# A change to a kernel

A Trainium2 kernel in raw Bass. Each change is traced through the code before it is run; then its result is given, and at the end why.

## The inputs

From the reference program:

~~~python
D_MODEL = 1024
BATCH = 1
SEQ = 512
DEPTH = 1
GLA_HEADS = 4
GLA_DK = 128
GLA_DV = 256
GLA_GATE_RANK = 16
GLA_GATE_NORM = 16.0
GLA_CHUNK = 64
SWA_HEADS = 16
SWA_KV_HEADS = 4
SWA_HEAD_DIM = 64
SWA_WINDOW = 128
SWA_BLOCK = 128
ROPE_THETA = 500000.0
ROPE_DIM = SWA_HEAD_DIM // 4
PEER_HEADS = 8
PEER_NKEYS = 128
PEER_EXPERTS = PEER_NKEYS * PEER_NKEYS
PEER_QDIM = 256
PEER_TOPK = 16
PEER_TOKEN_BLOCK = 128
NORM_EPS = 1e-6
GLA_KW = GLA_HEADS * GLA_DK
GLA_VW = GLA_HEADS * GLA_DV
SWA_QW = SWA_HEADS * SWA_HEAD_DIM
SWA_KVW = SWA_KV_HEADS * SWA_HEAD_DIM
IN_SPLITS = (GLA_KW, GLA_KW, GLA_VW, GLA_VW, GLA_GATE_RANK, SWA_QW, SWA_KVW, SWA_KVW, D_MODEL, D_MODEL)
IN_WIDTH = sum(IN_SPLITS)
IN_SPLIT_POINTS = tuple(int(v) for v in np.cumsum(IN_SPLITS)[:-1])
N_HEADS_A = 8
HEAD_DIM_A = 64
ROPE_DIM_A = HEAD_DIM_A // 4
NOPE_DIM_A = HEAD_DIM_A - ROPE_DIM_A
KV_RANK = 128
IDX_HEADS = 8
IDX_DIM = 32
IDX_ROPE_DIM = IDX_DIM // 4
TOPK_MAX = 256
N_HEADS_B = 8
def setup_inputs(seed=0):
    out = dict(first_inputs(seed))
    for name, value in second_inputs(seed + 1).items():
        if name != "x":
            out[name + "_2"] = value
    return out
def setup_inputs(seed=0):
    import zlib
    import numpy as np
    out = dict(_drawn_inputs(seed))
    spreads = {}
    factors = {'norm_mix_g': 3.385,
     'b_gk': 3.519,
     'gla_norm_g': 6.246,
     'q_norm_g': 8.0,
     'k_norm_g': 8.0,
     'attn_sinks': 64.0,
     'norm_ffn_g': 8.0,
     'w_peer_q': 3.375,
     'peer_sub_keys': 3.372,
     'peer_u': 3.667,
     'peer_v': 3.343,
     'g_mix_2': 3.458,
     'g_kv_2': 28.946,
     'g_out_a_2': 64.0,
     'g_out_b_2': 64.0,
     'g_ffn_2': 37.198}
    for name, (base, spread) in spreads.items():
        noise = np.random.default_rng([zlib.crc32(name.encode()), seed]).standard_normal(out[name].shape)
        drawn = base * np.exp(spread * noise) if base else spread * noise
        out[name] = jnp.asarray(drawn.astype(out[name].dtype))
    for name, factor in factors.items():
        out[name] = (out[name] * factor).astype(out[name].dtype)
    return out
~~~

## The kernel

This version passes the check below. Parts that the changes do not touch are left out, as marked.

~~~python
from contextlib import ExitStack
import numpy as np
import concourse.bass as bass
from concourse import mybir
F32 = mybir.dt.float32
F32R = mybir.dt.float32r
I32 = mybir.dt.int32
U32 = mybir.dt.uint32
ALU = mybir.AluOpType
ACT = mybir.ActivationFunctionType
AX = mybir.AxisListType
T, D = 512, 1024
NB = T // 128
NC = D // 128
EPS = 1e-6
NEG = -1e30
GONE = -3e38
# ... lines 18 to 20 left out
R = 2
UNIT = 2048
def const_table():
    p = np.arange(128)
    cols, at = [], {}
    def add(name, a):
        a = np.asarray(a, np.float32).reshape(128, -1)
        at[name] = (sum(c.shape[1] for c in cols), a.shape[1])
# ... lines 29 to 51 left out
class Tok:
    def __init__(self, sem=None, value=None):
        self.sem, self.value, self.used = sem, value, False
class Queue:
    def __init__(self, sem):
        self.sem, self.items, self.last, self.pending = sem, [], None, []
    def __call__(self, emit, *waits, chain=True):
        waits = [w for w in flat(waits) if w is not None]
        if chain and self.last is not None:
            waits.append(self.last)
# ... lines 62 to 65 left out
        tok = Tok(self.sem)
        self.items.append((emit, waits, tok))
        self.last = tok
        return tok
    def number(self):
        n = 0
        for _, _, tok in self.items:
            if tok.sem is self.sem and tok.used:
                n += 1
                tok.value = n
    def play(self, eng):
        seen = {}
        for emit, waits, tok in self.items:
            need = {}
            for w in waits:
                k = id(w.sem)
                if w.value > need.get(k, (None, 0))[1]:
                    need[k] = (w.sem, w.value)
# ... lines 84 to 88 left out
            if tok.sem is not self.sem:
                ins.then_inc(tok.sem, 16)
            elif tok.used:
                ins.then_inc(self.sem, 1)
def flat(x):
    for y in x:
        if isinstance(y, (list, tuple)):
# ... lines 96 to 102 stand in the diff
        ncst = sum(n for _, n in at.values())
        cst = ctx.enter_context(nc.sbuf_tensor("cst", [128, ncst], F32))
        Xt = ctx.enter_context(nc.sbuf_tensor("xres", [128, NB * D], F32))
        Hh = ctx.enter_context(nc.sbuf_tensor("ht_hi", [128, NC * T], F32R))
# ... lines 107 to 115 stand in the diff
        V = Queue(sem("s_dve"))
        G = Queue(sem("s_pool"))
        S = Queue(sem("s_sp"))
        engines = [P, A, V, G]
        def c(name):
            o, n = at[name]
            return cst[:, o:o + n]
        X = Xt[:, :].rearrange("p (b d) -> p b d", b=NB)
        HTh = Hh[:, :].rearrange("p (c t) -> p c t", c=NC)
        HTl = Hl[:, :].rearrange("p (c t) -> p c t", c=NC)
        ident = c("ident")
        one = c("one")
        dma_count = {}
        def dma(s, dst, src, *waits):
            dma_count[id(s)] = dma_count.get(id(s), 0) + 16
            tok = Tok(s, dma_count[id(s)])
            waits = [w for w in flat(waits) if w is not None]
            for w in waits:
                w.used = True
            S.items.append((lambda e: e.dma_start(dst, src), waits, tok))
            return tok
        def barrier(*more):
            toks = [e.last for e in engines if e.last is not None] + [m for m in flat(more)]
            for e in engines:
                e.pending = e.pending + toks
            return toks
        def at_(o, n):
            assert o + n <= SCR
            return scr[:, o:o + n]
        bank_free = [[] for _ in range(8)]
        bank_at = [0]
        def bank():
            b = bank_at[0] % 8
            bank_at[0] += 1
            free = bank_free[b]
            bank_free[b] = []
            return b, PSt[:, b * 512:(b + 1) * 512], free
        slot_sem = [sem(f"s_slot{i}") for i in range(R)]
        slot_free = [[] for _ in range(R)]
        slot_n = [0]
        def load(*pieces):
            i = slot_n[0] % R
            slot_n[0] += 1
            view = ring[:, i * UNIT:(i + 1) * UNIT]
            toks = [dma(slot_sem[i], dst(view), src, slot_free[i] if k == 0 else [])
                    for k, (dst, src) in enumerate(pieces)]
            slot_free[i] = []
            return i, view, toks
        part_free = [[] for _ in range(2)]
        part_n = [0]
        def split(n, *pieces):
# ... lines 167 to 172 left out
            t2 = V(lambda e: e.tensor_tensor(lo, raw[:, 0:n], hi.bitcast(F32), ALU.subtract), tl, t1, part_free[k],
# ... lines 174 to 184 left out
        def take():
            while len(ahead) < 2 and plan:
                n, pieces = plan.pop(0)
                ahead.append(split(n, *pieces))
            return ahead.pop(0)
# ... lines 190 to 192 left out
        def evac_parts(hi, lo, src, *waits):
            t1 = A(lambda e: e.activation(hi, src, ACT.Copy), *waits, chain=False)
            t2 = V(lambda e: e.tensor_tensor(lo, src, hi.bitcast(F32), ALU.subtract), *waits, t1, chain=False)
            return [t1, t2]
        def wcols(w, a, n, o=0, width=None):
            wd = width or n
            return (lambda v: v[:, 0:NC * wd].rearrange("p (c n) -> p c n", c=NC)[:, :, o:o + n],
                    w.rearrange("(c p) n -> p c n", p=128)[:, :, a:a + n])
        s_cst = sem("s_cst")
        t_cst = dma(s_cst, cst[:, :], inp["cst"])
        s_x = sem("s_x")
        t_x = dma(s_x, X, inp["x"].rearrange("o (b p) d -> p (o b) d", p=128))
        small_n = [0]
        def small(dst, src, *waits):
            small_n[0] += 1
            return dma(sem(f"s_small{small_n[0]}"), dst, src, *waits)
        def bcast(dst, row, *waits):
            return small(dst, row.partition_broadcast(128), *waits)
# ... lines 211 to 215 left out
        def evac(dst, src, *waits):
            evac_i[0] += 1
            if evac_i[0] % 2:
                return A(lambda e: e.activation(dst, src, ACT.Copy), *waits, chain=False)
            return V(lambda e: e.tensor_copy(dst, src), *waits, chain=False)
# ... lines 221 to 224 left out
        def transposes(src, dst, n, *waits, parted=False):
# ... lines 226 to 238 left out
        def matmuls(ps, pairs, *waits):
            n = len(pairs)
            for i, (l, r) in enumerate(pairs):
                t = P(lambda e, i=i, l=l, r=r: e.matmul(ps, l, r, start=(i == 0), stop=(i == n - 1)),
                      waits if i == 0 else [], chain=False)
            return t
        def norm_T(gain, shift, o, *waits):
# ... lines 246 to 248 left out
            for b in range(NB):
                t = A(lambda e, b=b: e.activation(hb[b % 2], X[:, b, :], ACT.Square, accum_out=ss[:, b:b + 1]), waits)
# ... lines 251 to 264 left out
        def three(lh, ll, rh, rl):
            return [(lh, rh), (lh, rl), (ll, rh)]
# ... lines 267 to 271 left out
        def rows_major(wv, n, blk, th, tw):
            b, ps, free = bank()
            tk = slice(blk * 128, (blk + 1) * 128)
# ... lines 275 to 277 left out
        def cview(v, n):
            return v[:, 0:NC * n].rearrange("p (c n) -> p c n", c=NC)
        def bc(ap, shape):
            return ap.broadcast_to(shape)
        def softmax_T(SS, H, L, PT, mrow, nrow, den, sink, es, t_in):
# ... lines 283 to 287 left out
            for h in range(H):
                t2 = A(lambda e, h=h: e.activation(SS[:, h, :], SS[:, h, :], ACT.Exp, bias=nrow[:, h:h + 1],
                                                   accum_out=den[:, h:h + 1]), t, chain=False)
            if sink is not None:
                t2 = A(lambda e: e.activation(es, es, ACT.Exp), t)
# ... lines 293 to 307 left out
        def log_sigmoid(z, t1, dst, *waits):
            t = A(lambda e: e.activation(t1, z, ACT.Abs), waits)
# ... lines 310 to 314 left out
        def dump(name, ap, *waits):
            if dbg is not None and name in dbg:
                shp = [s for s in ap.shape]
                o = nc.dram_tensor("dbg_" + name, shp, F32, kind="ExternalOutput").ap()
                s = sem("s_dbg_" + name)
                finish.append(dma(s, o, ap, [e.last for e in engines], waits))
                return True
        OAT_O, OBT_O = SCR - 4096, SCR - 8192
        w1, w2 = inp["w_in"], inp["w_in_2"]
        def plan_experts(ut, vt):
            def up_unit(u):
                planned(UNIT, (lambda v: v, ut[u]))
# ... lines 327 to 337 stand in the diff
        plan_cols(w1, 3088, 14)
        plan_cols(inp["w_peer_q"].rearrange("o a b -> (o a) b"), 0, 8)
        plan_experts(inp["peer_u"], inp["peer_v"])
        plan_cols(w2, 512, 1)
        planned(NC * 192, wcols(w2, 768, 184, 0, 192), wcols(w2, 2488, 8, 184, 192))
        plan_cols(w2, 0, 2)
        plan_cols(w2, 952, 6)
        plan_cols(inp["w_peer_q_2"].rearrange("o a b -> (o a) b"), 0, 4)
        plan_experts(inp["peer_u_2"], inp["peer_v_2"])
        def row(name):
            return inp[name] if len(inp[name].shape) == 1 else inp[name].rearrange("o d -> (o d)")
        def gla():
            gain = at_(0, D)
            t_g = bcast(gain, row("norm_mix_g"))
            th = norm_T(gain, None, D, t_x, t_g)
            bar = barrier()
# ... lines 354 to 371 left out
            for (dst, a) in ((QT, 0), (KT, 512)):
                for s in range(2):
                    i, v, tw = take_cols()
# ... lines 375 to 380 left out
            i, v, tw = take_cols(128)
# ... lines 382 to 386 left out
            for s in range(4):
                i, v, tw = take_cols()
# ... lines 389 to 497 left out
            barrier()
# ... lines 499 to 502 left out
            bar = barrier()
            dump("oat", OAT)
            return w1, th, OAT, bar
        w1, th, OAT, bar = gla()
        def sliding(w1, th, bar):
# ... lines 508 to 560 left out
            barrier()
# ... lines 562 to 597 left out
            barrier()
# ... lines 599 to 601 left out
        def join(w1, th, OAT, OBT):
# ... lines 603 to 606 left out
            for (o, wb, OT) in ((4624, "w_branch_a", OAT), (5648, "w_branch_b", OBT)):
                t_gate = [None] * NC
                for s in range(4):
                    i, v, tw = take_cols()
# ... lines 611 to 617 left out
                for s in range(4):
                    i, v, tw = load(wcols(inp[wb].rearrange("o a b -> (o a) b"), 256 * s, 256))
# ... lines 620 to 635 left out
            for s in range(4):
                i, v, tw = load(wcols(inp["w_out"].rearrange("o a b -> (o a) b"), 256 * s, 256))
                w = cview(v, 256)
                for blk in range(NB):
                    b, ps, free = bank()
                    t = matmuls(ps[:, 0:256], [(MT[:, cc, blk * 128:(blk + 1) * 128], w[:, cc, :]) for cc in range(NC)],
                                t_m, tw, free)
                    xv = X[:, blk, s * 256:(s + 1) * 256]
                    t = V(lambda e, xv=xv, ps=ps: e.tensor_tensor(xv, xv, ps[:, 0:256], ALU.add), t, chain=False)
                    bank_free[b] = [t]
                slot_free[i] = [P.last]
            bar = barrier()
# ... lines 648 to 677 stand in the diff
            t_b = bcast(mod, mod_d[3072 * part:3072 * part + 2 * D], waits)
            t_g = bcast(gb, row(g_name), waits)
            gs = mod[:, D:2 * D]
# ... lines 681 to 709 stand in the diff
            F16 = at_(o + 512, 256)
            BV = at_(o + 768, 128).rearrange("p (h k) -> p h k", h=8)
            BP = at_(o + 896, 128).bitcast(U32).rearrange("p (h k) -> p h k", h=8)
            HL = [at_(o + 1024 + 128 * r, 128) for r in range(2)]
            HF = [at_(o + 1280 + 128 * r, 128) for r in range(2)]
# ... lines 715 to 726 stand in the diff
                    for m in range(n):
# ... lines 728 to 897 stand in the diff
        th = norm_T(gs1, sh1, 0, t_mod)
        bar = barrier()
        def sparse(w2, th, bar):
            QA = at_(0, 2048).rearrange("p (b n) -> p b n", b=NB)
            KRP = at_(2048, 512).rearrange("p (b n) -> p b n", b=NB)
            IKP = at_(2560, 512).rearrange("p (b r n) -> p b r n", b=NB, r=4)
            RTMP = at_(3072, 1024)
# ... lines 905 to 915 left out
            SCO, SCW = at_(21248, 512), at_(21760, 512)
# ... lines 917 to 1000 left out
            barrier(t_wuk, t_wuv)
            for n in range(NB):
                L = 128 * (n + 1)
                SS = at_(0, 8 * L).rearrange("p (h k) -> p h k", h=8)
# ... lines 1005 to 1068 left out
            bar = barrier()
            return M2, MIX, bar
        M2, MIX, bar = sparse(w2, th, bar)
        def forgetting(w2, th, M2, MIX, bar):
# ... lines 1073 to 1097 left out
            for k, dst in enumerate((QBT, KBT)):
                for s in range(2):
                    i, v, tw = take_cols()
# ... lines 1101 to 1107 left out
            for s in range(2):
                i, v, tw = take_cols()
# ... lines 1110 to 1115 left out
            for n in range(NB):
                L = 128 * (n + 1)
                SS = at_(0, 8 * L).rearrange("p (h k) -> p h k", h=8)
# ... lines 1119 to 1140 left out
            bar = barrier()
            return bar
        bar = forgetting(w2, th, M2, MIX, bar)
        def mixed(MIX, ga1, bar):
# ... lines 1145 to 1163 left out
            for s in range(4):
                i, v, tw = load(wcols(inp["w_out_2"].rearrange("o a b -> (o a) b"), 256 * s, 256))
                w = cview(v, 256)
                for blk in range(NB):
                    b, ps, free = bank()
                    t = matmuls(ps[:, 0:256], [(MT[:, cc, blk * 128:(blk + 1) * 128], w[:, cc, :]) for cc in range(NC)],
                                t_mt, tw, free)
                    xv = X[:, blk, s * 256:(s + 1) * 256]
                    m = blk % 2
                    t = V(lambda e, ps=ps, s=s, m=m: e.tensor_tensor(TB[:, m, 0:256], ps[:, 0:256], ga1[:, s * 256:(s + 1) * 256], ALU.mult), t, t_ga1)
                    V(lambda e, xv=xv, m=m: e.tensor_tensor(xv, xv, TB[:, m, 0:256], ALU.add))
                    bank_free[b] = [t]
                slot_free[i] = [P.last]
            bar = barrier()
            dump("x3", X)
            return bar
# ... lines 1180 to 1190 stand in the diff
        for b in range(NB):
            t = A(lambda e, b=b: e.activation(at_(2048, D), X[:, b, :], ACT.Square, accum_out=ssf[:, b:b + 1]))
        t = rstd_of(ssf, D, t)
        for b in range(NB):
            V(lambda e, b=b: e.scalar_tensor_tensor(out=X[:, b, :], in0=X[:, b, :], scalar=ssf[:, b:b + 1], in1=gf,
                                                    op0=ALU.mult, op1=ALU.mult), t, t_gf, chain=False)
        s_out = sem("s_out")
        t_out = dma(s_out, out.rearrange("o (b p) d -> p (o b) d", p=128), X, barrier())
        finish.append(t_out)
        for w in finish:
# ... lines 1201 to 1207 stand in the diff
            S.play(e)
            for w in finish:
                e.wait_ge(w.sem, w.value)
        @block.scalar
        def _(e):
            A.play(e)
        @block.vector
        def _(e):
            V.play(e)
        @block.tensor
        def _(e):
            P.play(e)
        @block.gpsimd
        def _(e):
            G.play(e)
def _arrays(inputs):
    a = {k: np.asarray(v) for k, v in inputs.items()}
    table, at = const_table()
# ... lines 1226 to 1235 left out
    sent["c_2"] = np.ascontiguousarray(a["c_2"].reshape(NC, 128).T)
# ... lines 1237 to 1241 left out
    return sent, at
NAMES = ["x", "norm_mix_g", "w_in", "w_gk2", "b_gk", "gla_norm_g", "q_norm_g", "k_norm_g", "attn_sinks",
         "w_branch_a", "w_branch_b", "w_out", "norm_ffn_g", "w_peer_q", "peer_sub_keys", "peer_u", "peer_v",
         "c_2", "positions_2", "w_ada_2", "b_ada_2", "g_mix_2", "w_in_2", "g_kv_2", "w_uk_2", "w_uv_2", "b_forget_2",
         "g_out_a_2", "g_out_b_2", "w_out_2", "g_ffn_2", "w_peer_q_2", "peer_keys1_2", "peer_keys2_2", "peer_u_2",
         "peer_v_2", "g_final_2"]
def make(nc, sent, at, dbg=None):
# ... lines 1249 to 1257 stand in the diff
    sent, at = _arrays(inputs)
    nc = _bacc.Bacc("TRN2", target_bir_lowering=False, num_devices=1)
    make(nc, sent, at)
    r = _run(nc, [{f"in_{k}": v for k, v in sent.items()}], core_ids=[0])
    return r.results[0]["out_x"]
~~~

## The check

Each version is built for the chip and then run in the instruction-level simulator with its race detector on. The run must end, and the outputs must be finite and agree with the reference within bounds. A version can fail by a data race, a semaphore race, a deadlock, NaN or inf, wrong values, a read of memory that it has not written, or a refusal by the build. The simulator fills memory that was never written with NaN and refuses most reads of bytes that still belong to an earlier tile. The race detector takes semaphore waits and drains, with what follows from them, as order. Queue order serves between TensorE's matmuls and transposes, except in the row-tile case below; on another engine it does not order a compute instruction's write after an earlier compute instruction's read, whatever the distance. It also counts as data races, when nothing orders them, two engines on one PSUM bank and 32-partition quadrant, reads included; two matmuls from different row tiles of one tiling mode into one bank and quadrant; and two Pool instructions in which different Q7 cores both read or both write the same 16 partitions, the cores being counted from each operand's start partition. A wait on an engine's compute instruction covers its earlier compute instructions. Most reads of SBUF or PSUM bytes last written under another tensor's name are refused, padding included.

## Change 1, to the kernel above

~~~diff
--- before.py
+++ after.py
@@ -96,7 +96,7 @@
             yield from flat(y)
         else:
             yield y
-def build(nc, inp, out, at, gbuf, mod_d, dbg=None):
+def build(nc, inp, out, at, gbuf, hbuf, mod_d, dbg=None):
     with ExitStack() as ctx:
         def sem(name):
             return ctx.enter_context(nc.semaphore(name))
@@ -107,9 +107,8 @@
         Hl = ctx.enter_context(nc.sbuf_tensor("ht_lo", [128, NC * T], F32R))
         ring = ctx.enter_context(nc.sbuf_tensor("ring", [128, R * UNIT], F32))
         parts = ctx.enter_context(nc.sbuf_tensor("parts", [128, 2 * 2 * UNIT], F32R))
-        SCR = 26000
-        phase = ExitStack()
-        scr = phase.enter_context(nc.sbuf_tensor("scr1", [128, SCR], F32))
+        SCR = 26112
+        scr = ctx.enter_context(nc.sbuf_tensor("scr", [128, SCR], F32))
         PSt = ctx.enter_context(nc.psum_tensor("ps", [128, 8 * 512], F32))
         P = Queue(sem("s_pe"))
         A = Queue(sem("s_act"))
@@ -327,11 +326,10 @@
             def down_unit(u):
                 planned(UNIT, (lambda v: v.rearrange("p (j n) -> p j n", j=2),
                                vt.rearrange("o (p j) n -> p (o j) n", j=128)[:, 2 * u:2 * u + 2, :]))
-            up_unit(0)
-            for u in range(1, 64):
+            for u in range(64):
                 up_unit(u)
-                down_unit(u - 1)
-            down_unit(63)
+            for u in range(64):
+                down_unit(u)
         plan_cols(w1, 0, 4)
         plan_cols(w1, 3072, 1, 128)
         plan_cols(w1, 1024, 8)
@@ -648,30 +646,45 @@
             dump("x1", X)
             return bar
         bar = join(w1, th, OAT, OBT)
-        def modulation(o, bar):
-            ct = at_(o, 8)
-            bd = [at_(o + 8 + 512 * k, 512) for k in range(2)]
-            md = [at_(o + 1032 + 512 * k, 512) for k in range(2)]
+        s_mw, s_mb, s_md = [[sem(f"s_{n}{k}") for k in range(2)] for n in ("mw", "mb", "md")]
+        def modulation(o, o_c, bar):
+            ct = at_(o_c, 8)
+            mw = [at_(o + 1024 * k, 1024).rearrange("p (c n) -> p c n", c=NC) for k in range(2)]
+            tm = at_(o + 2048, 1024).rearrange("p (c n) -> p c n", c=NC)
+            bd = [at_(o + 3072 + 256 * k, 256) for k in range(2)]
+            md = [at_(o + 3584 + 256 * k, 256) for k in range(2)]
             t_c = small(ct, inp["c_2"], bar)
             t_c = A(lambda e: e.activation(ct, ct, ACT.Silu), t_c)
-            wa = inp["w_ada_2"].rearrange("o a b -> (o a) b")
-            sb, sm = [sem("s_mb0"), sem("s_mb1")], [sem("s_md0"), sem("s_md1")]
-            b_free, stored = [bar, bar], [None, None]
-            for s in range(24):
-                i, v, tw = load(wcols(wa, 256 * s, 256))
-                w = cview(v, 256)
-                k = s % 2
-                cols = slice(256 * s, 256 * s + 256)
-                t_b = dma(sb[k], bd[k][0:1, 0:256], inp["b_ada_2"][:, cols], b_free[k])
+            wa = inp["w_ada_2"].rearrange("o (c p) n -> p (o c) n", p=128)
+            w_free, b_free, stored, t_w, t_b = [bar, bar], [bar, bar], [None, None], [None, None], [None, None]
+            tm_free = None
+            def fetch(s):
+                t_w[s % 2] = dma(s_mw[s % 2], mw[s % 2], wa[:, :, 128 * s:128 * s + 128], w_free[s % 2])
+                if s % 2 == 0:
+                    k = s // 2 % 2
+                    t_b[k] = dma(s_mb[k], bd[k][0:1, :], inp["b_ada_2"][:, 128 * s:128 * s + 256], b_free[k])
+            fetch(0)
+            for s in range(48):
+                if s + 1 < 48:
+                    fetch(s + 1)
+                w, k, h = mw[s % 2], s // 2 % 2, s % 2 * 128
+                w_free[s % 2] = G(lambda e, w=w: e.tensor_tensor(tm, w, bc(ct.unsqueeze(2), [128, NC, 128]), ALU.mult),
+                                  t_c, t_w[s % 2], tm_free)
+                for n in (4, 2, 1):
+                    t = G(lambda e, n=n: e.tensor_tensor(tm[:, 0:n, :], tm[:, 0:n, :], tm[:, n:2 * n, :], ALU.add))
+                yield
                 b, ps, free = bank()
-                t = matmuls(ps[0:1, 0:256], [(ct[:, cc:cc + 1], w[:, cc, :]) for cc in range(NC)], t_c, tw, free)
-                t = V(lambda e, k=k, ps=ps: e.tensor_tensor(md[k][0:1, 0:256], ps[0:1, 0:256], bd[k][0:1, 0:256], ALU.add),
-                      t, t_b, stored[k], chain=False)
+                tm_free = t = matmuls(ps[0:1, 0:128], [(one, tm[:, 0, :])], t, free)
+                t = V(lambda e, k=k, h=h, ps=ps: e.tensor_tensor(
+                    md[k][0:1, h:h + 128], ps[0:1, 0:128], bd[k][0:1, h:h + 128], ALU.add),
+                    t, t_b[k], stored[k], chain=False)
                 bank_free[b] = [t]
-                b_free[k] = t
-                slot_free[i] = [P.last]
-                stored[k] = dma(sm[k], mod_d.rearrange("(o n) -> o n", o=1)[:, cols], md[k][0:1, 0:256], t)
-            return stored
+                if s % 2:
+                    b_free[k] = t
+                    stored[k] = dma(s_md[k], mod_d.rearrange("(o n) -> o n", o=1)[:, 128 * s - 128:128 * s + 128],
+                                    md[k][0:1, :], t)
+            t_ms.extend(stored)
+        t_ms = []
         def modulated(part, o, o_tmp, g_name, *waits):
             mod = at_(o, 2 * D)
             gb = at_(o_tmp, D)
@@ -681,29 +694,29 @@
             t = V(lambda e: e.scalar_tensor_tensor(out=gs, in0=gs, scalar=1.0, in1=gb, op0=ALU.add, op1=ALU.mult),
                   t_g, t_b)
             return mod[:, 0:D], gs, t
-        s_gs = [sem("s_gs0"), sem("s_gs1")]
-        s_gt = [sem(f"s_gt{i}") for i in range(3)]
-        def peer(tag, gain, shift, gate_row, t_gain, keys, nq):
+        s_gs, s_hs, s_hl = [[sem(f"s_{n}{i}") for i in range(2)] for n in ("gs", "hs", "hl")]
+        s_gl = [sem(f"s_gl{i}") for i in range(3)]
+        NU = 64
+        def peer(gain, shift, gate_row, t_gain, keys, nq, aside):
             th = norm_T(gain, shift, 0, t_gain)
-            barrier()
-            QP = at_(0, nq * 512).rearrange("p (j t) -> p j t", j=nq)
+            bar = barrier()
+            QP = at_(0 if nq == 16 else 12288, nq * 512).rearrange("p (b j t) -> p b j t", b=NB, j=nq)
+            SCS = [at_(2048 * r, 2048) for r in range(NB)]
             t_qp = []
             for s in range(nq // 2):
                 i, v, tw = take_cols()
                 for j in range(2):
                     b, ps, t = cols_major(v, j * 128, th, tw)
-                    t = evac(QP[:, 2 * s + j, :], ps, t)
+                    t = evac(QP[:, :, 2 * s + j, :], ps.rearrange("p (b t) -> p b t", b=NB), t)
                     bank_free[b] = [t]
                     t_qp.append(t)
                 part_free[i] = [P.last]
             o = 8192
-            SC = at_(o, 2048)
             S2 = at_(o + 2048, 2048).rearrange("p (g n) -> p g n", g=16)
             CA = at_(o + 4096, 2048).rearrange("p (h a b) -> p h a b", h=8, a=16)
             EQ = at_(o + 6144, 2048).rearrange("p (h a b) -> p h a b", h=8, a=16)
             C2 = S2.rearrange("p g n -> p (g n)").rearrange("p (h n) -> p h n", h=8)
             CAf = CA.rearrange("p h a b -> p h (a b)")
-            SCg = SC.rearrange("p (g n) -> p g n", g=16)
             o += 8192
             T16 = at_(o, 256).rearrange("p (g k) -> p g k", g=16)
             I16 = at_(o + 256, 256).bitcast(U32).rearrange("p (g k) -> p g k", g=16)
@@ -715,12 +728,37 @@
             IX = [at_(o + 1536 + 128 * r, 128) for r in range(2)]
             GA = at_(o + 1792, 128).rearrange("p (h k) -> p h k", h=8)
             sm = at_(o + 1920, 8)
-            assert o + 1928 <= 20480
-            RT = [at_(SCR - 1536 + 512 * r, 512) for r in range(3)]
+            o += 2048
+            RT = [at_(o + 512 * r, 512) for r in range(3)]
+            WT = at_(o + 1536, 2048).rearrange("p (r j t) -> p r j t", r=2, j=2)
+            GS = [at_(4096 * r, 4096).rearrange("p (i t) -> p i t", t=32) for r in range(2)]
+            OH = [at_(8192 + 1024 * r, 1024).rearrange("p (q s n) -> p q s n", q=4, s=2) for r in range(4)]
+            GB = [at_(12288 + 2048 * r, 2048).rearrange("p (b j t) -> p b j t", b=16, j=4) for r in range(3)]
+            HB = [at_(SCR - 4096 + 2048 * r, 2048).rearrange("p (j t) -> p j t", j=4) for r in range(2)]
             ik, kv, tk = keys()
             it16 = c("iota")[:, 0:16]
-            for tb in range(NB):
-                t_sc = []
+            iota = c("iota")
+            t_h, t_g, t_w = {}, {}, {}
+            def keep(u):
+                t_h[u] = dma(s_hs[u % 2], hbuf[u // 2][:, 1024 * (u % 2):1024 * (u % 2) + 1024],
+                             WT[:, u % 2, :, :].rearrange("p j t -> p (j t)"), t_h[u])
+            def up(u):
+                i, (uh, ul), tw = take()
+                uh, ul = [x.rearrange("p (c j n) -> p c j n", c=NC, j=2) for x in (uh, ul)]
+                if u > 0:
+                    keep(u - 1)
+                t_h[u] = []
+                for j in range(2):
+                    b, ps, free = bank()
+                    t = matmuls(ps, [x for cc in range(NC) for x in three(
+                        uh[:, cc, j, :], ul[:, cc, j, :], HTh[:, cc, :], HTl[:, cc, :])], tw, free)
+                    t = A(lambda e, j=j, ps=ps: e.activation(WT[:, u % 2, j, :], ps, ACT.Gelu),
+                          t, t_h[u - 2] if u > 1 else bar, chain=False)
+                    bank_free[b] = [t]
+                    t_h[u].append(t)
+                part_free[i] = [P.last]
+            def scores(tb):
+                toks = []
                 for q in range(4):
                     b, ps, free = bank()
                     n = 4 if nq == 16 else 2
@@ -728,170 +766,195 @@
                         j = q * n + m
                         wd = 512 // n
                         t = matmuls(ps[:, m * wd:(m + 1) * wd],
-                                    [(QP[:, j, tb * 128:(tb + 1) * 128], kv(j))], t_qp, tk, free if m == 0 else [])
-                    t = A(lambda e, q=q, ps=ps: e.activation(SC[:, q * 512:(q + 1) * 512], ps, ACT.Copy), t, V.last,
+                                    [(QP[:, tb, j, :], kv(j))], t_qp, tk, free if m == 0 else [])
+                    t = A(lambda e, q=q, ps=ps: e.activation(SCS[tb][:, q * 512:(q + 1) * 512], ps, ACT.Copy), t,
                           chain=False)
                     bank_free[b] = [t]
-                    t_sc.append(t)
+                    toks.append(t)
                 if tb == NB - 1 and ik is not None:
                     slot_free[ik] = [P.last]
-                def top16(n, src, work, vals, idx, *waits):
-                    for g in range(n):
-                        V(lambda e, g=g: e.max(vals[:, g, 0:8], src[:, g, :]), waits if g == 0 else [], chain=(g == 0))
-                    for g in range(n):
-                        V(lambda e, g=g: e.max_index(idx[:, g, 0:8], vals[:, g, 0:8], src[:, g, :]), chain=(g == 0))
-                    for g in range(n):
-                        V(lambda e, g=g: e.match_replace(work[:, g, :], vals[:, g, 0:8], src[:, g, :], GONE), chain=False)
-                    for g in range(n):
-                        V(lambda e, g=g: e.max(vals[:, g, 8:16], work[:, g, :]), chain=(g == 0))
-                    for g in range(n):
-                        V(lambda e, g=g: e.max_index(idx[:, g, 8:16], vals[:, g, 8:16], work[:, g, :]), chain=(g == 0))
-                top16(16, SCg, S2, T16, I16, t_sc)
-                V(lambda e: e.tensor_copy(F16, I16.rearrange("p g k -> p (g k)")))
-                Tv = T16.rearrange("p (h s) k -> p h s k", s=2)
-                Fv = F16.rearrange("p (h s k) -> p h s k", h=8, s=2)
-                V(lambda e: e.tensor_tensor(CA, bc(Tv[:, :, 0, :].unsqueeze(3), [128, 8, 16, 16]),
-                                            bc(Tv[:, :, 1, :].unsqueeze(2), [128, 8, 16, 16]), ALU.add))
-                top16(8, CAf, C2, BV, BP)
-                BPf = BP.rearrange("p h k -> p (h k)")
-                V(lambda e: e.tensor_scalar(HL[0].bitcast(U32), BPf, 4, None, ALU.logical_shift_right))
-                V(lambda e: e.tensor_scalar(HL[1].bitcast(U32), BPf, 15, None, ALU.bitwise_and), chain=False)
-                for r in range(2):
-                    V(lambda e, r=r: e.tensor_copy(HF[r], HL[r].bitcast(U32)))
-                    V(lambda e, r=r: e.tensor_tensor(
-                        EQ, bc(HF[r].rearrange("p (h k) -> p h k", h=8).unsqueeze(3), [128, 8, 16, 16]),
-                        bc(it16.unsqueeze(1).unsqueeze(1), [128, 8, 16, 16]), ALU.is_equal))
-                    V(lambda e, r=r: e.tensor_tensor(EQ, EQ, bc(Fv[:, :, r, :].unsqueeze(2), [128, 8, 16, 16]), ALU.mult))
-                    t_ix = V(lambda e, r=r: e.tensor_reduce(IX[r].rearrange("p (h k) -> p h k", h=8), EQ, AX.X, ALU.add),
-                             P.last if r == 0 else None)
-                t = V(lambda e: e.tensor_tensor(GA, BV, bc(BV[:, :, 0:1], [128, 8, 16]), ALU.subtract))
-                t = A(lambda e: e.activation(GA, GA, ACT.Exp), t)
-                V(lambda e: e.tensor_reduce(sm, GA, AX.X, ALU.add), t)
-                V(lambda e: e.reciprocal(sm, sm))
-                t_ga = V(lambda e: e.tensor_tensor(GA, GA, bc(sm.unsqueeze(2), [128, 8, 16]), ALU.mult))
-                b, ps, free = bank()
-                for r, src in enumerate((IX[0], IX[1], GA.rearrange("p h k -> p (h k)"))):
-                    t = P(lambda e, r=r, src=src, ps=ps: e.transpose(ps[:, r * 128:(r + 1) * 128], src, ident),
-                          t_ix, t_ga, free, chain=False)
-                for r in range(3):
-                    t2 = A(lambda e, r=r, ps=ps, tb=tb: e.activation(RT[r][:, tb * 128:(tb + 1) * 128],
-                                                                    ps[:, r * 128:(r + 1) * 128], ACT.Copy), t)
-                bank_free[b] = [t2]
-            barrier()
-            GS = [at_(8192 * r, 8192).rearrange("p (i t) -> p i t", t=64) for r in range(2)]
-            OH = [at_(16384 + 1024 * r, 1024).rearrange("p (q s n) -> p q s n", q=4, s=2) for r in range(4)]
-            oh_free = [None] * 4
-            gs_free = [None] * 2
-            iota = c("iota")
-            t_store = []
-            for u in range(8):
-                for k in range(16):
-                    r = k % 4
-                    for q in range(4):
-                        tt = u * 64 + k * 4 + q
-                        V(lambda e, r=r, q=q, tt=tt: e.tensor_scalar(
-                            OH[r][:, q, 0, :], iota, RT[0][:, tt:tt + 1], RT[2][:, tt:tt + 1], ALU.is_equal, ALU.mult),
-                            oh_free[r] if q == 0 else None, chain=False)
-                        t = V(lambda e, r=r, q=q, tt=tt: e.tensor_scalar(
-                            OH[r][:, q, 1, :], iota, RT[1][:, tt:tt + 1], None, ALU.is_equal), chain=False)
+                return toks
+            def top16(n, src, work, vals, idx, cost, *waits):
+                for g in range(n):
+                    V(lambda e, g=g: e.max(vals[:, g, 0:8], src[:, g, :]), waits if g == 0 else [], chain=(g == 0))
+                yield cost
+                for g in range(n):
+                    V(lambda e, g=g: e.max_index(idx[:, g, 0:8], vals[:, g, 0:8], src[:, g, :]), chain=(g == 0))
+                yield cost
+                for g in range(n):
+                    V(lambda e, g=g: e.match_replace(work[:, g, :], vals[:, g, 0:8], src[:, g, :], GONE), chain=False)
+                yield cost
+                for g in range(n):
+                    V(lambda e, g=g: e.max(vals[:, g, 8:16], work[:, g, :]), chain=(g == 0))
+                yield cost
+                for g in range(n):
+                    V(lambda e, g=g: e.max_index(idx[:, g, 8:16], vals[:, g, 8:16], work[:, g, :]), chain=(g == 0))
+                yield cost
+            t_rt = []
+            def choose():
+                t_sc = [scores(tb) for tb in range(NB)]
+                turned = None
+                for tb in range(NB):
+                    yield from top16(16, SCS[tb].rearrange("p (g n) -> p g n", g=16), S2, T16, I16, 3.0, t_sc)
+                    V(lambda e: e.tensor_copy(F16, I16.rearrange("p g k -> p (g k)")))
+                    Tv = T16.rearrange("p (h s) k -> p h s k", s=2)
+                    Fv = F16.rearrange("p (h s k) -> p h s k", h=8, s=2)
+                    V(lambda e, Tv=Tv: e.tensor_tensor(CA, bc(Tv[:, :, 0, :].unsqueeze(3), [128, 8, 16, 16]),
+                                                       bc(Tv[:, :, 1, :].unsqueeze(2), [128, 8, 16, 16]), ALU.add))
+                    yield 2.5
+                    yield from top16(8, CAf, C2, BV, BP, 2.7)
+                    BPf = BP.rearrange("p h k -> p (h k)")
+                    V(lambda e: e.tensor_scalar(HL[0].bitcast(U32), BPf, 4, None, ALU.logical_shift_right))
+                    V(lambda e: e.tensor_scalar(HL[1].bitcast(U32), BPf, 15, None, ALU.bitwise_and), chain=False)
+                    for r in range(2):
+                        V(lambda e, r=r: e.tensor_copy(HF[r], HL[r].bitcast(U32)))
+                        V(lambda e, r=r: e.tensor_tensor(
+                            EQ, bc(HF[r].rearrange("p (h k) -> p h k", h=8).unsqueeze(3), [128, 8, 16, 16]),
+                            bc(it16.unsqueeze(1).unsqueeze(1), [128, 8, 16, 16]), ALU.is_equal))
+                        yield 3.0
+                        V(lambda e, r=r, Fv=Fv: e.tensor_tensor(EQ, EQ, bc(Fv[:, :, r, :].unsqueeze(2), [128, 8, 16, 16]),
+                                                                ALU.mult))
+                        t_ix = V(lambda e, r=r: e.tensor_reduce(IX[r].rearrange("p (h k) -> p h k", h=8), EQ, AX.X,
+                                                                ALU.add), turned)
+                        yield 4.4
+                    t = V(lambda e: e.tensor_tensor(GA, BV, bc(BV[:, :, 0:1], [128, 8, 16]), ALU.subtract), turned)
+                    t = A(lambda e: e.activation(GA, GA, ACT.Exp), t)
+                    V(lambda e: e.tensor_reduce(sm, GA, AX.X, ALU.add), t)
+                    V(lambda e: e.reciprocal(sm, sm))
+                    t_ga = V(lambda e: e.tensor_tensor(GA, GA, bc(sm.unsqueeze(2), [128, 8, 16]), ALU.mult))
+                    yield 8.0
                     b, ps, free = bank()
-                    for q in range(4):
-                        t2 = matmuls(ps[:, q * 128:(q + 1) * 128], [(OH[r][:, q, 0, :], OH[r][:, q, 1, :])],
-                                     t, free if q == 0 else [])
-                    oh_free[r] = t2
-                    t3 = A(lambda e, u=u, k=k, ps=ps: e.activation(
-                        GS[u % 2][:, :, 4 * k:4 * k + 4].rearrange("p i t -> p t i"),
-                        ps.rearrange("p (t i) -> p t i", t=4), ACT.Copy), t2, gs_free[u % 2], chain=False)
-                    bank_free[b] = [t3]
-                gs_free[u % 2] = dma(s_gs[u % 2], gbuf[u].rearrange("p i t -> p (i t)"),
-                                     GS[u % 2].rearrange("p i t -> p (i t)"), t3)
-                t_store.append(gs_free[u % 2])
-            bar = barrier(t_store[-2:])
-            nonlocal scr, phase
-            phase.close()
-            phase = ExitStack()
-            WP = phase.enter_context(nc.sbuf_tensor(f"wparts{tag}", [128, 4096], F32R))
-            scr = phase.enter_context(nc.sbuf_tensor(f"scr{tag}m", [128, SCR - 4096], F32))
-            NU = 64
-            Wh = [WP[:, 2048 * r:2048 * r + 1024].rearrange("p (j t) -> p j t", j=2) for r in range(2)]
-            Wl = [WP[:, 2048 * r + 1024:2048 * r + 2048].rearrange("p (j t) -> p j t", j=2) for r in range(2)]
-            GB = [at_(2048 * r, 2048).rearrange("p (b j t) -> p b j t", b=8, j=4) for r in range(3)]
-            WT = at_(6144, 2048).rearrange("p (j t) -> p j t", j=4)
-            gate = at_(8192, D)
-            ACC = at_(9216, 4096).rearrange("p (b d) -> p b d", b=NB)
-            Y = X
-            if gate_row is not None:
-                Y = ACC
-                t_gate = bcast(gate, gate_row, bar)
-                t_acc = G(lambda e: e.memset(ACC, 0.0))
+                    for r, src in enumerate((IX[0], IX[1], GA.rearrange("p h k -> p (h k)"))):
+                        turned = P(lambda e, r=r, src=src, ps=ps: e.transpose(ps[:, r * 128:(r + 1) * 128], src, ident),
+                                   t_ix, t_ga, free, chain=False)
+                    for r in range(3):
+                        t = A(lambda e, r=r, ps=ps, tb=tb: e.activation(RT[r][:, tb * 128:(tb + 1) * 128],
+                                                                        ps[:, r * 128:(r + 1) * 128], ACT.Copy),
+                              turned, chain=False)
+                    bank_free[b] = [t]
+                    t_rt.append(t)
+            def spread():
+                routed = [P.last, V.last, t_rt]
+                oh_free = [routed] * 4
+                gs_free = [routed] * 2
+                for u in range(16):
+                    for k in range(8):
+                        r = k % 4
+                        for q in range(4):
+                            tt = u * 32 + k * 4 + q
+                            V(lambda e, r=r, q=q, tt=tt: e.tensor_scalar(
+                                OH[r][:, q, 0, :], iota, RT[0][:, tt:tt + 1], RT[2][:, tt:tt + 1], ALU.is_equal, ALU.mult),
+                                oh_free[r] if q == 0 else None, chain=False)
+                            t = V(lambda e, r=r, q=q, tt=tt: e.tensor_scalar(
+                                OH[r][:, q, 1, :], iota, RT[1][:, tt:tt + 1], None, ALU.is_equal), chain=False)
+                        b, ps, free = bank()
+                        for q in range(4):
+                            t2 = matmuls(ps[:, q * 128:(q + 1) * 128], [(OH[r][:, q, 0, :], OH[r][:, q, 1, :])],
+                                         t, free if q == 0 else [])
+                        oh_free[r] = t2
+                        t3 = A(lambda e, u=u, k=k, ps=ps: e.activation(
+                            GS[u % 2][:, :, 4 * k:4 * k + 4].rearrange("p i t -> p t i"),
+                            ps.rearrange("p (t i) -> p t i", t=4), ACT.Copy), t2, gs_free[u % 2], chain=False)
+                        bank_free[b] = [t3]
+                        yield GROUP
+                    gs_free[u % 2] = t_g[u] = dma(
+                        s_gs[u % 2], gbuf[:, :, u, :].rearrange("g p n -> p g n"),
+                        GS[u % 2].rearrange("p (g j) t -> p g (j t)", j=4), t3)
+            spare = 8.0
+            GROUP = spare / 4
+            at_u, owed = 0, 0.0
+            for work in (choose, spread):
+                for cost in work():
+                    owed += cost
+                    while owed >= spare:
+                        owed -= spare
+                        if at_u < NU:
+                            up(at_u)
+                            at_u += 1
+                            next(aside, None)
+            while at_u < NU:
+                up(at_u)
+                at_u += 1
+                next(aside, None)
+            for _ in aside:
+                pass
+            keep(NU - 1)
+            t_up = P.last
+            bar = [A.last, V.last, G.last, t_ms]
+            Wp = [Hh[:, 2048 * r:2048 * r + 2048] for r in range(2)] + [Hl[:, 2048 * r:2048 * r + 2048] for r in range(2)]
+            Wp = [x.rearrange("p (s j t) -> p s j t", s=2, j=2) for x in Wp]
+            w_free = [t_up] * 4
             gb_free = [bar] * 3
-            t_gb = [None] * 3
-            w_free = [None] * 2
-            wt_free = [None] * 4
-            t_w = {}
-            def up(u):
-                i, (uh, ul), tw = take()
-                uh, ul = [x.rearrange("p (c j n) -> p c j n", c=NC, j=2) for x in (uh, ul)]
+            hb_free = [bar] * 2
+            t_gb, t_hb = [None] * 3, [None] * 2
+            def fetch(g):
+                t_gb[g % 3] = dma(s_gl[g % 3], GB[g % 3].rearrange("p b j t -> p (b j t)"),
+                                  gbuf[g].rearrange("p b n -> p (b n)"), gb_free[g % 3], list(t_g.values()))
+                t_hb[g % 2] = dma(s_hl[g % 2], HB[g % 2].rearrange("p j t -> p (j t)"), hbuf[g], hb_free[g % 2],
+                                  t_h[2 * g], t_h[2 * g + 1])
+            def weigh(u):
                 g = u // 2
-                if u % 2 == 0:
-                    t_gb[g % 3] = dma(s_gt[g % 3], GB[g % 3].rearrange("p b j t -> p b (j t)"),
-                                      gbuf[:, :, 4 * g:4 * g + 4, :].rearrange("b p j t -> p b (j t)"),
-                                      gb_free[g % 3], t_store)
-                toks = []
+                if u % 2 == 0 and g + 1 < NU // 2:
+                    fetch(g + 1)
+                t_w[u] = []
                 for j in range(2):
                     m = (2 * u + j) % 4
-                    b, ps, free = bank()
-                    t = matmuls(ps, [x for cc in range(NC) for x in three(
-                        uh[:, cc, j, :], ul[:, cc, j, :], HTh[:, cc, :], HTl[:, cc, :])], tw, free)
-                    t = A(lambda e, m=m, ps=ps: e.activation(WT[:, m, :], ps, ACT.Gelu), t, wt_free[m], chain=False)
-                    bank_free[b] = [t]
-                    t = V(lambda e, j=j, m=m: e.tensor_tensor(
-                        WT[:, m, :].rearrange("p (b t) -> p b t", b=8),
-                        WT[:, m, :].rearrange("p (b t) -> p b t", b=8), GB[g % 3][:, :, m, :], ALU.mult),
-                        t, t_gb[g % 3], chain=False)
+                    hv = HB[g % 2][:, m, :]
+                    t = V(lambda e, hv=hv, m=m: e.tensor_tensor(
+                        hv.rearrange("p (b t) -> p b t", b=16), hv.rearrange("p (b t) -> p b t", b=16),
+                        GB[g % 3][:, :, m, :], ALU.mult), t_gb[g % 3], t_hb[g % 2], chain=False)
                     if m == 3:
                         gb_free[g % 3] = t
-                    wt_free[m] = evac_parts(Wh[u % 2][:, j, :], Wl[u % 2][:, j, :], WT[:, m, :], t, w_free[u % 2])
-                    toks += wt_free[m]
-                t_w[u] = toks
-                part_free[i] = [P.last]
+                    t = evac_parts(Wp[u % 4][:, 0, j, :], Wp[u % 4][:, 1, j, :], hv, t, w_free[u % 4])
+                    t_w[u] += t
+                if u % 2:
+                    hb_free[g % 2] = t_w[u]
+            free8 = [bank_free[b] for b in range(8)]
             def down(u):
                 i, (vh, vl), tw = take()
                 vh, vl = [x.rearrange("p (j n) -> p j n", j=2) for x in (vh, vl)]
                 for blk in range(NB):
                     for s in range(2):
-                        b, ps, free = bank()
+                        b = 2 * blk + s
                         tk, sl = slice(blk * 128, (blk + 1) * 128), slice(s * 512, (s + 1) * 512)
-                        t = matmuls(ps, [x for j in range(2) for x in three(
-                            Wh[u % 2][:, j, tk], Wl[u % 2][:, j, tk], vh[:, j, sl], vl[:, j, sl])], t_w[u], tw, free)
-                        yv = Y[:, blk, sl]
-                        t = V(lambda e, ps=ps, yv=yv: e.tensor_tensor(yv, yv, ps, ALU.add), t, t_acc if gate_row is not None else None,
-                              chain=(blk + s == 0))
-                        bank_free[b] = [t]
-                w_free[u % 2] = P.last
+                        pairs = [x for j in range(2) for x in three(
+                            Wp[u % 4][:, 0, j, tk], Wp[u % 4][:, 1, j, tk], vh[:, j, sl], vl[:, j, sl])]
+                        for k, (l, r) in enumerate(pairs):
+                            P(lambda e, b=b, k=k, l=l, r=r: e.matmul(
+                                PSt[:, b * 512:(b + 1) * 512], l, r, start=(u == 0 and k == 0),
+                                stop=(u == NU - 1 and k == 5), skip_group_check=True),
+                                [t_w[u], tw] if k == 0 else [], free8[b] if u == 0 and k == 0 else [], chain=False)
+                w_free[u % 4] = P.last
                 part_free[i] = [P.last]
-            up(0)
-            for u in range(1, NU):
-                up(u)
-                down(u - 1)
-            down(NU - 1)
-            if gate_row is not None:
-                for blk in range(NB):
-                    t = V(lambda e, blk=blk: e.tensor_tensor(ACC[:, blk, :], ACC[:, blk, :], gate, ALU.mult), t_gate)
-                    V(lambda e, blk=blk: e.tensor_tensor(X[:, blk, :], X[:, blk, :], ACC[:, blk, :], ALU.add))
-            bar = barrier()
-            phase.close()
-            phase = ExitStack()
-            scr = phase.enter_context(nc.sbuf_tensor(f"scr{tag}e", [128, SCR], F32))
-            return bar
+            gate = at_(0, D)
+            t_gate = bcast(gate, gate_row, bar) if gate_row is not None else None
+            fetch(0)
+            weigh(0)
+            for u in range(NU):
+                if u + 1 < NU:
+                    weigh(u + 1)
+                down(u)
+            t_y = P.last
+            for blk in range(NB):
+                for s in range(2):
+                    b = 2 * blk + s
+                    ps = PSt[:, b * 512:(b + 1) * 512]
+                    xv = X[:, blk, s * 512:(s + 1) * 512]
+                    if gate_row is not None:
+                        ps = at_(1024 + 512 * b, 512)
+                        t = V(lambda e, b=b, s=s, ps=ps: e.tensor_tensor(
+                            ps, PSt[:, b * 512:(b + 1) * 512], gate[:, s * 512:(s + 1) * 512], ALU.mult), t_y, t_gate,
+                            list(t_g.values()))
+                    t = V(lambda e, xv=xv, ps=ps: e.tensor_tensor(xv, xv, ps, ALU.add), t_y)
+                    bank_free[b] = [t]
+            return barrier()
         gain = at_(4096, D)
         t_g = bcast(gain, row("norm_ffn_g"), bar)
         def keys1():
             i, v, tw = load((lambda v: v[:, 0:2048].rearrange("p (g n) -> p g n", g=16), inp["peer_sub_keys"]))
             return i, (lambda j: v[:, j * 128:(j + 1) * 128]), tw
-        bar = peer("p", gain, None, None, t_g, keys1, 16)
+        bar = peer(gain, None, None, t_g, keys1, 16, modulation(SCR - 4096, 18312, bar))
         dump("x2", X)
-        t_ms = modulation(8192, bar)
         sh1, gs1, t_mod = modulated(0, SCR - 3072, 4096, "g_mix_2", bar, t_ms)
         ga1 = at_(SCR - 1024, D)
         t_ga1 = bcast(ga1, mod_d[2 * D:3 * D], bar, t_ms)
@@ -1180,11 +1243,11 @@
         bar = mixed(MIX, ga1, bar)
         sh2, gs2, t_mod = modulated(1, 20480, 4096, "g_ffn_2", bar, t_ms)
         def keys2():
-            kd = at_(23552, 256)
+            kd = at_(8192, 256)
             t = G(lambda e: e.memset(kd, 0.0))
             t = [small(kd[64 * r:64 * r + 64, 128 * r:128 * r + 128], inp[f"peer_keys{r + 1}_2"], t) for r in range(2)]
             return None, (lambda j: kd), t
-        peer("q", gs2, sh2, mod_d[5 * D:6 * D], t_mod, keys2, 8)
+        peer(gs2, sh2, mod_d[5 * D:6 * D], t_mod, keys2, 8, iter(()))
         gf = at_(0, D)
         ssf = at_(D, 4)
         t_gf = bcast(gf, row("g_final_2"), barrier())
@@ -1201,7 +1264,6 @@
             w.used = True
         for q in engines:
             q.number()
-        ctx.enter_context(phase)
         block = ctx.enter_context(nc.Block())
         @block.sync
         def _(e):
@@ -1249,9 +1311,10 @@
     inp = {k: nc.dram_tensor(f"in_{k}", v.shape, mybir.dt.from_np(v.dtype), kind="ExternalInput").ap()
            for k, v in sent.items()}
     out = nc.dram_tensor("out_x", (1, T, D), F32, kind="ExternalOutput").ap()
-    gbuf = nc.dram_tensor("gbuf", (8, 128, 128, 64), F32, kind="Internal").ap()
+    gbuf = nc.dram_tensor("gbuf", (32, 128, 16, 128), F32, kind="Internal").ap()
+    hbuf = nc.dram_tensor("hbuf", (32, 128, 2048), F32, kind="Internal").ap()
     mod_d = nc.dram_tensor("mod_d", (6 * D,), F32, kind="Internal").ap()
-    build(nc, inp, out, at, gbuf, mod_d, dbg)
+    build(nc, inp, out, at, gbuf, hbuf, mod_d, dbg)
 def kernel(**inputs):
     import concourse.bacc as _bacc
     from concourse.bass_utils import run_bass_kernel_spmd as _run
~~~

### Trace

1. The diff, hunk by hunk.
 - `build` and `make`: new DRAM `hbuf` (32,128,2048); `gbuf` becomes (32,128,16,128).
 - `SCR` 26000 to 26112; one tensor `scr` for the whole kernel, no `phase`, no `wparts`.
 - `plan_experts`: 64 up units, then 64 down units.
 - `modulation`: a generator of 48 half columns on Pool, with `mw`, `tm`, `bd`, `md`, semaphores `s_mw`, `s_mb`, `s_md`.
 - `peer`: `choose`/`spread` interleaved with `up`; GELU results go to `hbuf`; `down` accumulates in all eight banks; `Wp` is laid over `Hh`/`Hl`.
 - Callers: `keys2` puts `kd` at 8192; `modulation(SCR - 4096, 18312, bar)` is passed as `aside`.

2. Space. Per partition: `xres` 4096 words, `ht_hi` and `ht_lo` 4096 each, `ring` 4096, `parts` 8192, `scr` 26112: 50688 words, 202752 bytes. The usable space is about 208 KiB, leaving about 10,000 bytes for `cst`. The old peak used `scr` 26000, or 4096 + 21904 = 26000 in the mixed phase. Growth is 112 words, 448 bytes. `cst` holds at least ident, one and iota; its total is not printed, so the sum cannot be closed.

3. Scratch map of `peer`. nq=16: QP 0..8192, S2 10240..12288, CA 12288..14336, EQ 14336..16384, T16 from 16384, GA 18176, `sm` 18304..18312. `o` becomes 18432; RT 18432..19968, WT 19968..22016. `ct` at 18312..18320 sits in the gap before 18432. modulation: 22016 + 2048 + 1024 + 512 + 512 = 26112 (`md[1]` ends at 22016+3584+512 = 26112). GS 0..8192, OH 8192..12288, GB 12288..18432, HB 22016..26112. Everything is inside SCR.

4. Does SCS overwrite QP while it is still read? For nq=16, QP[b] occupies 2048*b..2048*b+2048 (16 j of 128), exactly SCS[b]. `scores(tb)` reads QP[:, tb, j, :] for all 16 j over four banks, but `SCS[tb][:, q*512...]` is written by A after only that q's matmuls. Quarter q of SCS is columns q*512..; QP j = 4q..4q+3 occupies the same 512 columns. The write waits on t, the last of those matmuls, and P order covers the earlier ones. Closed. For nq=8 QP is at 12288..16384, SCS 0..8192, `kd` 8192..8448. CA and EQ (12288..16384) then overwrite QP: the first CA write follows `top16` on SCS[0] with t_sc, all scores of every tb, since `t_sc` holds them all. Closed by `top16(..., t_sc)`, whose list includes A tokens that followed the last matmul of each bank.

5. `gain` at 4096..5120 in the first call, and the `norm_T` workspace at 0: QP writes wait on what? `cols_major` matmuls read HT, written by A and V inside norm_T; evac writes scratch after a matmul that waited on th. In the old code a `barrier()` stood after norm_T, and it still stands as `bar = barrier()`. `pending` is attached to each engine's next item. Closed. In the second call `gs2` sits at 21504..22528 and `sh2` at 20480, overlapping WT 19968..22016 and read in norm_T; WT writes come after the barrier.

6. modulation start. `small(ct, ..., bar)` takes the bar from join; but the generator first runs at `next(aside)`, after norm_T. The area 22016..26112 and 18312 must be unused by norm_T(…, o=0) and by earlier phases: join's bar covers the earlier ones. OAT_O = 22016 and OBT_O = 17920 lie there; join's last readers precede `bar`. norm_T at o = 0 uses low columns. Closed by bar.

7. Pool chain. `w_free` G op reads mw, ct and writes tm, waiting t_c, t_w, tm_free. `bc(ct.unsqueeze(2), [128,8,128])` shape matches [128,8,128]. Adds n=4,2,1: each G is chained to the last, in0 and out are the same slice, in1 disjoint. Different-core rule: all operands start at partition 0. The matmul reads `one` as a 128-column (or narrower) lhsT with out `ps[0:1]`. If `one` is 128 wide, the output must be 128 rows. `c("one")` width is set in left-out lines; `one` is used elsewhere only in left-out lines. A width of 1 column would fit [128,1] with 1 output partition. The lines that fix it are left out.

8. DMA in modulation: `t_w` on s_mw[k]: fetch(s+1) waits w_free[(s+1)%2], the G op of s-1, whose issue waited on that buffer's previous load. Each semaphore has one DMA in flight. fetch(s=2): k=1, b_free[1] = bar. fetch(4): k=0, b_free[0] is the V add of s=1, emitted in iteration 1 and so before iteration 3's fetch(4). Closed. `stored[k]` for s_md[k]: the next DMA on s_md[0] waits t of s=5, and the V adds at s=4, 5 waited stored[0]. `w` lambda binds w; `tm_free` is read at trace time. `t_b[k]` in the V add is a token resolved immediately. V waits `t` with chain=False: writes of md halves disjoint, ordered to the DMA by the V token (a wait on a later V instruction covers earlier ones).

9. `tm_free` holds the matmul token, and the next G waits on it. The generator yields between the adds and the matmul, so t is the last G add. 48 yields against 64 `next` calls, then `for _ in aside`. Closed. `t_ms.extend` runs at the end; `bar = [..., t_ms]` then reads it. The second peer uses the same t_ms, complete.

10. `keep(u-1)` in `up(u)`: DMA of WT[:, (u-1)%2], wait t_h[u-1] (list of two A tokens). It then sets t_h[u-1] to the DMA token. `up(u)` waits t_h[u-2], kept during up(u-1). s_hs[u%2]: the store of u waits A writes that waited the store of u-2. The lambda `WT[:, u % 2, j, :]` binds u through the function's own scope, so it is fixed per call. `ps`, `j` bound. Closed. Sync-queue blocking: S is in order; keep(u-1) sits after `take()` loads for later units. Those loads wait on ring slots freed by splits, and splits wait `part_free`, whose matmuls precede up(u) in P. P's up(u-1) needs a bank freed by A; A's gelu for u-1 waits the store of u-3, which was issued earlier on S. Loads queued before keep(u-3) in `take()` of up(u-2) are for unit u-1 (ahead 2): they need ring slots freed by splits of unit u-3, whose parts need matmuls of u-5. No cycle.

11. Bank ring: choose and spread take banks interleaved with up. A gelu in A order ahead of an RT copy is no cycle, as all queues follow trace order. S carries gs stores: GS store u waits t3 (A), traced before. Loads after it are traced after. Consistent.

12. GS/OH overlay: GS 0..8192 over SCS, OH over `kd` and S2. `routed` = P.last, V.last, t_rt at first `spread` step. V reads SCS; covered by V.last for A's GS write. OH writes (V) over S2 (V, last V reads) wait on V.last, and over 8192..10240 `kd`, read by P earlier: covered by P.last. But `oh_free[r]` is replaced by later matmuls; each r gets routed once. RT is read by V after t_rt. Closed. `gs_free[u%2]` for u=0,1: routed; subsequent k of the same u repeat it. For u≥2, A waits the store.

13. gbuf: `gbuf[:, :, u, :].rearrange("g p n -> p g n")`: [128,32,128]; source [128,32,(4 32)=128]. GS[p=row, i, t]: i = 4g+j. matches GB[p, b=16, j, t=32]. HB is [j=4, t=512], viewed b=16, t=32. Consistent. hbuf[g] holds units 2g, 2g+1 each [j,t]: m=(2u+j)%4. Closed.

14. Second phase: GB 12288..18432 over CA, EQ, GA, `ct`; HB over modulation's area. `bar` holds A.last, V.last, G.last, t_ms; GB loads also wait every t_g. P reads of IX/GA (transposes) precede A's RT copy, covered. `tm` (24064..25088), read by P: the V add after it is in V.last. HB with WT? 19968..22016, disjoint. `gate` at 0..1024 lies over GS[0]: `bcast(gate, gate_row, bar)` writes it by DMA. GS[0] is also being read by the stores `t_g[u]`, u even, last u=14. `bar` does not hold t_g. Does anything else order them? `fetch(0)` with `list(t_g.values())` comes after bcast on S. Before it: `keep(63)` waits only t_h[63]; a store's issue wait is its data. Sync waits in between: the last up units' loads. Does S wait for t_g[14]? A's t3 of u=14 waits store 12. No u=16 exists to wait on store 14. So the gate load is unordered with the read of GS[0] by store 14.

15. Does this matter to the detector? Timing: spread's cost is 128*2 = 256, or 32 units; choose's total is about 4*(15+2.5+13.5+14.8+8) = 215, or 26 units; some 5 up units follow. So in real time store 14 ends long before, but order needs a wait. The chain would be a semaphore wait on s_gs[0]'s last value preceding the bcast: none is printed. The second call has gate_row, so the pair occurs: DMA read of 0..4096 against DMA write of 0..1024. A plain transfer-completed view may not flag it; a detector that takes only semaphore waits and drains as order reports it. The write also cannot be ordered by the Sync queue, as the Trainium skill states two DMAs on one engine are not ordered without the completion semaphore.

16. Other places: `ps = at_(1024+512*b)` waits t_g explicitly. The down matmuls keep eight groups open, one per bank, start once per bank, legal. `Wp` over Hh/Hl waits t_up; writes are F32R under the same names. DVE in `evac_parts` writes lo after A's hi. hb_free covers reads of HB.

17. Weighing. The gate load over GS[0] has no wait on the even-u store, while the author added `list(t_g.values())` to the neighbouring scratch writes. The unseen `one` and `cst` widths remain open. The forecast is a data race between the `gate` broadcast and the store of GS[0] in the second call.

Verdict before the run: it fails with a data race (chance of passing: 35 in 100).

### Result

The version passed the check.

## Why change 1 passed

A near version failed with a data race:

~~~text
RaceCondition: Single-core race (core 0)
WRITE(scr) without proper synchronization with prior op READ(scr) which is PE instruction #11600, but this WRITE is only synchronized with PE instructions through #11590.
Prior Instruction I-25203 :  PE Matmult out=[dt.float32@ps_set+3328:[[4096, 128], [1, 256]]] in=[dt.float32@scr_set+4096:[[26112, 128], [1, 256]], dt.float32@scr_set+15744:[[26112, 128], [1, 128]]] start_tensor_calc=True stop_tensor_calc=True tile_size=(128, 128) tile_position=(0, 0)  update:S[s_pe]++1
[cut]
~~~

From that version to this one:

~~~diff
--- before.py
+++ after.py
@@ -1244,5 +1244,5 @@
         sh2, gs2, t_mod = modulated(1, 20480, 4096, "g_ffn_2", bar, t_ms)
         def keys2():
-            kd = at_(4096, 256)
+            kd = at_(8192, 256)
             t = G(lambda e: e.memset(kd, 0.0))
             t = [small(kd[64 * r:64 * r + 64, 128 * r:128 * r + 128], inp[f"peer_keys{r + 1}_2"], t) for r in range(2)]
~~~

The tight spot is the second `peer` call, where scratch is reused while `kd` is still a matmul operand. `scores` reads it through `kv(j)` for every `tb` up to 3, while ACT writes each `SCS[tb]` quarter after only that quarter's matmuls. `SCS` covers 0 to 8192 and `S2` starts at 10240, so `kd = at_(8192, 256)` lies outside both. The next printed writer there, `OH`, starts with `routed`, which holds `P.last`; TensorE completes matmuls in order, so that covers the `kd` reads.

With `kd = at_(4096, 256)` it lay in `SCS[2]`, first quarter. The message fits exactly: the read of 4096, 256 wide, is `kd`; 15744 is 12288 + 3*1024 + 3*128, so `tb` 3, `j` 3, in bank 6. The writer is not named, but likely the ACT copy to `SCS[2]` for `q` 0: ten matmuls separate its last one from the named read, as 11590 is from 11600. That wait reached its own quarter, not later readers of `kd`. The rule, a compute engine's write over bytes that another engine read needs a wait covering those earlier reads, comes from the check and the message.

On a chip. No chip run of this version is shown, and a pass in the simulator leaves that open.

The trace in hindsight. Steps 14 and 15 went wrong as a forecast. They took `bcast(gate, gate_row, bar)` against the store from `GS[0]` as a reported race; the run reported none. No printed wait on `t_g[14]` precedes that broadcast, but step 14's "unordered" does not follow from that: `bar` holds `A.last`, the GELU copy of `up(63)`, which waits on the store `keep(61)`, issued after store 14 on the same Sync queue. Step 15 set a view that may not flag the pair against a detector that takes only waits and drains, and step 17 then ranked the pair first. Why the checker accepts it is not shown. Step 15 also stretched the Trainium skill's DMA page: the page asks for the earlier DMA's completion semaphore where a later DMA reads what the earlier one wrote, and it says that a semaphore increment lands only after every earlier write from its SDMA engine. Both stores span 128 partitions and so use all 16 engines, so by that page the completed `keep(61)` puts store 14 before the broadcast. The passing version still has this pair.

Step 15 also miscounts: 26 + 32 units leave 6, not 5.

Step 4 wrote `SCS` 0..8192 and `kd` 8192..8448 without asking why `kd` must stay outside `SCS`; step 12 did close `kd` against `OH`. Asking who still reads `kd` when `SCS[2]` is written would have shown the real risk.

To carry over. When a change packs scratch more tightly, check each operand reused across a whole loop against every region that an earlier trip of that loop writes, since a wait on that trip's matmuls does not cover later trips' reads.
